# Three attention blocks with delta recurrence, memory attention and routed expert layers

A Trainium2 kernel in raw Bass, and a series of changes to it. Each change is traced through the code, then its result is given.

The kernel streams weight slots into two `raw` buffers, splits each into a high part on Activation and a low part on Vector, and lets the Tensor engine multiply them in three terms per product. Most projection results leave PSUM banks 4 to 7 for views of one shared SBUF arena, which successive phases carve up again with `at(kb, *shape)`. Early on, Activation copies bias vectors from PSUM into `vec_sb`, and Pool stores them to `bias_dram` with two DMAs that each add 16 to `vec_stored`. The recurrence, the attention units and the expert layers then run across Activation, Vector and Tensor. Since arena views overlap, named semaphores with cumulative counts are what order each reuse after the last access of the earlier view.

## The inputs

The reference program's inputs, by name, type and shape:

~~~text
x: float32 [1, 256, 1024]
mem: float32 [1, 256, 1024]
positions: int32 [1, 256]
attn_norm: float32 [1, 1024]
w_in: float32 [1, 1024, 2816]
da_q_norm: float32 [1, 2, 64]
da_k_norm: float32 [1, 2, 64]
da_lambda_q1: float32 [1, 64]
da_lambda_k1: float32 [1, 64]
da_lambda_q2: float32 [1, 64]
da_lambda_k2: float32 [1, 64]
da_subln: float32 [1, 128]
rw_mu: float32 [1, 1024]
rw_w0: float32 [1, 256]
rw_w2: float32 [1, 64, 256]
rw_a0: float32 [1, 256]
rw_a2: float32 [1, 64, 256]
rw_g2: float32 [1, 128, 256]
rw_k_k: float32 [1, 256]
rw_k_a: float32 [1, 256]
rw_r_k: float32 [1, 4, 64]
rw_gn_w: float32 [1, 256]
rw_gn_b: float32 [1, 256]
mem_norm: float32 [1, 1024]
w_mem_kv: float32 [1, 1024, 512]
mem_q_norm: float32 [1, 64]
mem_k_norm: float32 [1, 64]
w_out: float32 [1, 1024, 1024]
ffn_norm: float32 [1, 1024]
w_group_router: float32 [1, 1024, 4]
b_group_router: float32 [1, 4]
w_expert_router: float32 [1, 1024, 16]
b_expert_router: float32 [1, 16]
w_e_gate: float32 [1, 16, 1024, 512]
w_e_up: float32 [1, 16, 1024, 512]
w_e_down: float32 [1, 16, 512, 1024]
norm_g_2: float32 [2, 3, 1024]
final_g_2: float32 [1024]
rel_bias_table_2: float32 [32, 16]
ffn_w1_2: float32 [2, 2, 1024, 2816]
ffn_w3_2: float32 [2, 2, 1024, 2816]
ffn_w2_2: float32 [2, 2, 2816, 1024]
hyb_w_in_2: float32 [1, 1024, 2856]
hyb_cq_g_2: float32 [1, 256]
hyb_wq_b_2: float32 [1, 256, 512]
hyb_wq_idx_2: float32 [1, 256, 256]
hyb_w_out_2: float32 [1, 1024, 1024]
swa_w_in_2: float32 [1, 1024, 1280]
swa_sinks_2: float32 [1, 16]
swa_w_out_2: float32 [1, 1024, 1024]
~~~

## The kernel

This version passes the check below. Parts that the changes do not touch are left out, as marked.

~~~python
from contextlib import ExitStack
import numpy as np
import concourse.bass as bass
from concourse import mybir
F32 = mybir.dt.float32
F32R = mybir.dt.float32r
I32 = mybir.dt.int32
ALU = mybir.AluOpType
ACT = mybir.ActivationFunctionType
AX = mybir.AxisListType
P = 128
S = 256
T = S // P
D = 1024
KD = D // P
HD = 64
SLOT_TILES = 3
SLOT = KD * SLOT_TILES * P
GU = 2 * KD * P
BIG = 1e30
GONE = -3e38
D_FF, D_EXPERT, N_EXPERTS = 2816, 512, 16
FF_TILES = D_FF // P
EXPERT_TILES = D_EXPERT // P
MOE_TILES = N_EXPERTS * EXPERT_TILES
N_RW, N_QKV, N_MEM, N_OUT, N_HYB, N_SWA = 3, 5, 2, 3, 8, 4
# ... lines 27 to 39 left out
N_SLOTS = FFD0 + FF_TILES
PCOL = {}
# ... lines 42 to 45 left out
PCOLS = sum(n for _, n in PCOL.values())
PROW = {}
for _name, _n in (("gn_w", 256), ("gn_b", 256), ("final_g", 1024), ("b_router", 20), ("sinks", 16)):
    PROW[_name] = sum(n for _, n in PROW.values()), _n
PROWS = sum(n for _, n in PROW.values())
SMALLW = {}
for _name, _n in (("w2a2", 256), ("g2", 256), ("wq", 1536), ("router", 160)):
    SMALLW[_name] = sum(n for _, n in SMALLW.values()), _n
SMALLWS = sum(n for _, n in SMALLW.values())
LEVELS = (1, 2, 4, 8, 16, 32, 64)
CONSTS = {}
# ... lines 57 to 59 left out
CONSTW = sum(n for _, n in CONSTS.values())
DA_SLOPES = [2.0 ** (-8.0 * (h + 1) / 4) for h in range(4)]
KAPPA = float(np.exp(-0.5))
LAM_INIT = 0.8 - 0.6
RMS_EPS = 1e-6
RW_GN_EPS = 64e-5
def block_program(nc, wstream, x_in, mem_in, pos_in, pos_cols_in, pcol_in, prow_in, smallw_in, const_in, table_in, bias_lookup_in,
                  bias_dram, out):
    ctx = ExitStack()
    with ctx:
        def sb(name, shape, dt=F32):
            return ctx.enter_context(nc.sbuf_tensor(name, shape, dt))
        sems = {}
        def S_(name):
            if name not in sems:
                sems[name] = ctx.enter_context(nc.semaphore(name))
            return sems[name]
# ... lines 77 to 92 left out
        ps = ctx.enter_context(nc.psum_tensor("ps", [P, 8, 512], F32))
        def at(kb, *shape):
            n = int(np.prod(shape))
            o = int(kb * 256)
            assert o + n <= arena_kb * 256
            v = arena[:, o:o + n]
            names = "abcd"[:len(shape)]
            if len(shape) > 1:
                v = v.rearrange(f"p ({' '.join(names)}) -> p {' '.join(names)}", **dict(zip(names[1:], shape[1:])))
            return v
        def part(table, of, name):
            o, n = table[name]
            return of[:, o:o + n]
        def pc(name):
            return part(PCOL, pcol, name)
        def pr(name):
            return part(PROW, prow, name)
        def cst(name):
            return part(CONSTS, const, name)
        def sw(name):
            return part(SMALLW, smallw, name)
        ident = cst("ident")
        taken = [0]
        def stats(n):
            o = taken[0]
            taken[0] += n
            assert taken[0] <= 256
            return stat[:, o:o + n]
# ... lines 121 to 124 left out
        nsink = stats(8).rearrange("p (r m) -> p r m", m=2)
        esink = stats(8).rearrange("p (r m) -> p r m", m=2)
        den = stats(8).rearrange("p (r m) -> p r m", m=2)
        rden = stats(4).rearrange("p (r m) -> p r m", m=2)
        nlam1 = stats(1)
        lamp = stats(2)
        lame = stats(2)
        nlam = stats(1)
        qgain = stats(1)
        mqgain = stats(1)
        mixgain = stats(8)
        onegain = stats(8)
        hss = stats(48)
        hrs = stats(48)
        fac = stats(2)
        mid = stats(4)
        nmid = stats(4)
        m8 = stats(8)
        widx = stats(16).rearrange("p (t h) -> p t h", t=2)
        rw_st = stats(16)
        rw_st2 = stats(16)
        mixed = at(0, T, D)
        scaled = at(8, T, D)
        rw_c, rw_d, rw_x = at(8, KD, S), at(16, KD, S), at(24, KD, S)
        RW_BASE = 32
        two = {name: at(RW_BASE + 2 * i, 2, S) for i, name in enumerate(
            ("sig", "cum", "cumx", "a", "kk0", "sq", "kkn", "kp", "b", "tmp", "e0", "e1", "e2"))}
        rw_ar = at(58, 2, T, 2, P)
        rw_b, rw_k, rw_rk = at(62, 2, S), at(64, 2, S), at(66, 2, S)
        v_tok = at(68, T, S)
        b_tok, k_tok = at(70, S), at(71, S)
        g_tok = at(72, T, S)
        rw_tanh = at(74, S)
        rw_sg = at(75, S)
        rk_sum = at(76, T, 4)
        l1t, m1t, l2t, m2t = (at(8 + 4 * i, 8, P) for i in range(4))
        inv, invt, prod = (at(32 + 4 * i, 8, P) for i in range(3))
        levt = [at(44 + 4 * i, 8, P) for i in range(2)]
        rhs_sb, u_sb = at(24, 4, HD), at(25, 4, HD)
        s0 = at(26, 2, HD)
        y_sb, y_sq = at(28, T, 4, HD), at(30, T, 4, HD)
        qk = at(16, 2, T, 512)
        v_da = at(24, T, 512)
        qm = at(28, T, 256)
        mkv = at(30, T, 512)
        qkT = at(34, 2, 4, S)
        mqT, mkT = at(42, 2, S), at(44, 2, S)
        sq_buf = at(46, 2, T, 512)
        dist = at(54, T, S)
        se = at(66, 4, 2, S)
        pt = at(74, 2, 4, P)
        silu = at(0, 2, S)
        h32 = at(2, 2, S)
        gate_b = at(16, N_EXPERTS, S)
        rt_taken = [0]
        def rts(*shape):
            n = int(np.prod(shape))
            o = rt_taken[0]
            rt_taken[0] += n
            v = at(4, 1024)[:, o:o + n]
            return v if len(shape) == 1 else v.rearrange("p (a b) -> p a b", b=shape[1])
        rt_l, rt_em = rts(T, 20), rts(T, 16)
        rt_gm, rt_gx, rt_gs, rt_one = rts(T), rts(T, 4), rts(T), rts(T, 4)
        rt_m1, rt_m2, rt_h1, rt_h2, rt_t16 = rts(T), rts(T), rts(T, 16), rts(T, 16), rts(T, 16)
        rt_rank, rt_d21, rt_e21, rt_w1, rt_w2, rt_ps = rts(T), rts(T), rts(T), rts(T), rts(T), rts(T)
        rt_gate = rts(T, 16)
        zb = at(16, 16, 3 * P)
        h_qaT, h_kaT, h_qbT, h_kbT = (at(40 + 4 * i, 4, S) for i in range(4))
        h_va, h_vb = at(56, T, 512), at(60, T, 512)
        bz = at(8, 2, 2, S)
        cq, cqsq, cqT, qiT, kiT = at(66, T, S), at(68, T, S), at(70, 2, S), at(74, 2, S), at(12, S)
        relu = at(66, 4, 2, S)
        sc, scw, smask = at(13, T, S), at(15, S), at(64, T, S)
        s_qT, s_kT, s_v = at(40, 8, S), at(48, 2, S), at(50, T, P)
        vec_sb = at(40, 2, 512)
        tab, oh = at(44, 16), at(45, 2, 512)
        def n_dest(view, c):
            return lambda t, w: view[:, t, c:c + w]
        projections = {}
        for i in range(N_RW):
            projections[RW0 + i] = [("T", rw_c[:, 3 * i + j, :]) for j in range(3) if 3 * i + j < KD]
        flat = [("N", qk[:, 0], 128 * j) for j in range(4)] + [("N", qk[:, 1], 128 * j) for j in range(4)]
        flat += [("N", v_da, 128 * j) for j in range(4)] + [("N", qm, 128 * j) for j in range(2)]
        for i in range(N_QKV):
            projections[QKV0 + i] = flat[3 * i:3 * i + 3]
        flat = [("N", mkv, 128 * j) for j in range(4)]
        for i in range(N_MEM):
            projections[MEM0 + i] = flat[3 * i:3 * i + 3]
        for base in (OUT0, HOUT0, SOUT0):
            flat = [("N", x_res, 128 * j) for j in range(8)]
            for i in range(N_OUT):
                projections[base + i] = flat[3 * i:3 * i + 3]
        flat = [("T", v[:, j, :]) for v in (h_qaT, h_kaT, h_kbT) for j in range(4)] + [("T", kiT)]
        flat += [("N", cq, 0), ("N", cq, 128)] + [("N", v, 128 * j) for v in (h_va, h_vb) for j in range(4)]
        flat += [("W", widx, 0)]
        for i in range(N_HYB):
            projections[HYB0 + i] = flat[3 * i:3 * i + 3]
        flat = [("T", s_qT[:, j, :]) for j in range(8)] + [("T", s_kT[:, j, :]) for j in range(2)] + [("N", s_v, 0)]
        for i in range(N_SWA):
            projections[SWA0 + i] = flat[3 * i:3 * i + 3]
        proj_order = sorted(projections)
        proj_index = {n: i for i, n in enumerate(proj_order)}
        evac_until = lambda n: proj_index[n] + 1
        def psum_places(n):
            pair = 4 + 2 * (proj_index[n] % 2)
            tiles = projections[n]
            n_first = [j for j, it in enumerate(tiles) if it[0] != "T"]
            at_n = len(n_first) * P
            places, col = [], [at_n, at_n]
            k = 0
            for j, it in enumerate(tiles):
                if it[0] != "T":
                    c = (j - n_first[0]) * P
                    places.append((j, it, [ps[:, pair + t, c:c + P] for t in range(T)]))
                else:
                    b = k % 2 if col[k % 2] + S <= 512 else 1 - k % 2
                    places.append((j, it, [ps[:, pair + b, col[b]:col[b] + S]]))
                    col[b] += S
                    k += 1
            return pair, n_first, places
        units = []
        for h in range(4):
            for t in range(T):
                units.append(dict(kind="da", t=t, nk=t + 1, h=h, q=qkT[:, 0, h], k=qkT[:, 1, h]))
        for j in range(2):
            for t in range(T):
                units.append(dict(kind="mem", t=t, nk=T, q=mqT[:, j], k=mkT[:, j], col=768 + 128 * j,
                                  v=lambda m, kb, j=j: mkv[:, kb, 256 + 128 * j + 64 * m:256 + 128 * j + 64 * m + 64]))
        for kind, qv, kv, vv, col in (("a", h_qaT, h_kaT, h_va, 0), ("b", h_qbT, h_kbT, h_vb, 512)):
            for j in range(4):
                for t in range(T):
                    units.append(dict(kind=kind, t=t, nk=t + 1, q=qv[:, j], k=kv[:, j], col=col + 128 * j,
                                      z=zb[:, (0 if kind == "a" else 8) + 2 * j:(0 if kind == "a" else 8) + 2 * j + 2,
                                           P * (1 - t):P * 2],
                                      v=lambda m, kb, j=j, vv=vv: vv[:, kb, 128 * j + 64 * m:128 * j + 64 * m + 64]))
        for j in range(8):
            for t in range(T):
                units.append(dict(kind="c", t=t, nk=t + 1, q=s_qT[:, j], k=s_kT[:, j // 4], col=128 * j, j=j,
                                  z=zb[:, 2 * j:2 * j + 2, P * (1 - t):P * 2],
                                  v=lambda m, kb, j=j: s_v[:, kb, 64 * (j // 4):64 * (j // 4) + 64]))
        ATT1, ATT2, ATT3, ATT4 = (0, 12), (12, 20), (20, 28), (28, 44)
        DA_UNITS = 8
        def g_of(i):
            return pc("norm_g")[:, 8 * i:8 * i + 8]
        norms = [
            dict(src=None, gain=pc("attn_norm"), norm=True), dict(src=None, gain=pc("mem_norm"), norm=True),
            dict(src=mixed, gain=mixgain, norm=False), dict(src=x_res, gain=pc("ffn_norm"), norm=True),
            dict(src=x_res, gain=g_of(0), norm=True), dict(src=x_res, gain=g_of(1), norm=True),
            dict(src=mixed, gain=onegain, norm=False), dict(src=x_res, gain=g_of(2), norm=True),
# ... lines 274 to 281 left out
        def plus(value, i, per):
            return value if i is None else i * per + value
# ... lines 284 to 295 left out
            def load(i, slot):
                sp.dma_start(raw[:, slot, :], wstream[i]).then_inc(S_(f"raw_full{slot}"), 16)
# ... lines 298 to 314 left out
        def _(pool):
# ... lines 316 to 323 left out
            for v in range(2):
                row = vec_sb[0:16, v, P - 1:P]
                pool.dma_start(bias_dram[v], bass.AP(row.tensor, row.offset, [list(row.ap[0]), [-1, P], [1, 3 * P]])
                               ).then_inc(S_("vec_stored"), 16)
            pool.wait_ge(S_("l1t_ready"), 2)
            pool.wait_ge(S_("elem_done"), 1)
# ... lines 330 to 335 left out
            pool.dma_start(mem_sb[:, :, :], mem_in.rearrange("(t p) d -> p t d", p=P)).then_inc(S_("mem_loaded"), 16)
            pool.wait_ge(S_("vec_stored"), 32)
            pool.wait_ge(S_("y_added"), 1)
            pool.dma_start(zb, bias_dram[0].rearrange("h p c -> p h c")).then_inc(S_("bias_loaded"), 16)
# ... lines 340 to 353 left out
        def _(act):
            step = [0]
            def link(ins):
                step[0] += 1
                ins.then_inc(S_("act_step"), 1)
                act.wait_ge(S_("act_step"), step[0])
            def split_hi(n, part_, i=None, per=0):
                slot = n % 2
                lo, hi = (0, GU) if part_ == "gu" else (GU, SLOT)
                if n >= 2:
                    act.wait_ge(S_(f"{part_}_used"), plus(n - 1, i, per))
                act.wait_ge(S_(f"raw_full{slot}"), plus(16 * (n // 2 + 1), i, 8 * per))
                nc.scalar.activation(w_hi[:, slot, lo:hi], raw[:, slot, lo:hi], ACT.Copy).then_inc(
                    S_(f"hi_{part_}"), 1)
            def proj(n, evacuate=True):
                if n + 1 < N_SLOTS:
                    split_hi(n + 1, "gu")
                    split_hi(n + 1, "d")
                if not evacuate:
                    return
                act.wait_ge(S_("d_used"), n + 1)
                pair, n_first, places = psum_places(n)
                last = None
                groups = []
                for j, it, views in places:
                    if it[0] == "T":
                        groups.append((it[1], views[0]))
                    elif it[0] == "W":
                        groups += [(it[1][:, t, :], views[t][:, 0:8]) for t in range(T)]
                    else:
                        groups += [(it[1][:, t, it[2]:it[2] + P], views[t]) for t in range(T)]
                for dst, src in groups:
                    last = nc.scalar.activation(dst, src, ACT.Copy)
                last.then_inc(S_("evacuated"), 1)
            def norm(c, wait=None):
                n = norms[c]
                if wait:
                    act.wait_ge(S_(wait[0]), wait[1])
                if n["norm"]:
                    if c:
                        act.wait_ge(S_("xs_ready"), normed[c])
                    for t in range(T):
                        ins = nc.scalar.activation(scaled[:, t, :], n["src"][:, t, :], ACT.Square,
                                                   accum_out=ssq[:, t:t + 1])
                    link(ins)
                    nc.scalar.activation(std, ssq, ACT.Sqrt, bias=RMS_EPS, scale=1.0 / D).then_inc(S_("std_ready"), 1)
                for q in range(4):
                    act.wait_ge(S_("tr_ready"), 4 * c + q + 1)
                    for k in (2 * q, 2 * q + 1):
                        ins = nc.scalar.activation(xT_hi[:, k, :], ps[:, 4 + q, S * (k % 2):S * (k % 2) + S],
                                                   ACT.Copy, scale=n["gain"][:, k:k + 1])
                    ins.then_inc(S_("xt_hi"), 1)
            def exp_unit(u):
                un = units[u]
                w = un["nk"] * P
                act.wait_ge(S_("att_max"), u + 1)
                for m in range(2):
                    ins = nc.scalar.activation(se[:, u % 4, m, 0:w], se[:, u % 4, m, 0:w], ACT.Exp,
                                               bias=nmax[:, u % 4, m:m + 1], accum_out=den[:, u % 4, m:m + 1])
                if un["kind"] == "c":
                    ins = nc.scalar.activation(esink[:, u % 4], nsink[:, u % 4], ACT.Exp)
                ins.then_inc(S_("att_exp"), 1)
            def evac_unit(u):
                un = units[u]
                nb = un["nk"] * (1 if un["kind"] == "da" else 2)
                act.wait_ge(S_("att_tr"), u + 1)
                if u >= 2:
                    act.wait_ge(S_("att_pv"), u - 1)
                nc.scalar.activation(pt[:, u % 2, 0:nb].rearrange("p b t -> p (b t)"), ps[:, 4 + u % 2, 0:nb * P],
                                     ACT.Copy).then_inc(S_("att_pt"), 1)
            def attention(u0, u1):
                for i in range(u0, u1 + 3):
                    if i < u1:
                        exp_unit(i)
                    if u0 <= i - 2 < u1:
                        evac_unit(i - 2)
            def feed_forward(n0, tiles, f0):
                def tile(f, i=None, per=0):
                    n = n0 + f
                    if n + 1 < N_SLOTS:
                        split_hi(n + 1, "gu", i, per)
                    act.wait_ge(S_("gu_used"), plus(n + 1, i, per))
                    if f0 + f >= 2:
                        act.wait_ge(S_("h_ready"), plus(f0 + f - 1, i, per))
                    nc.scalar.activation(silu[:, f % 2, :], ps[:, 4 + f % 2, 0:S], ACT.Silu).then_inc(
                        S_("silu_ready"), 1)
                    if n + 1 < N_SLOTS:
                        split_hi(n + 1, "d", i, per)
                ff_loop(act, tile, tiles)
            act.dma_start(x_res[:, :, :], x_in.rearrange("(t p) d -> p t d", p=P)).then_inc(S_("x_loaded"), 16)
            act.dma_start(const[:, :], const_in).then_inc(S_("const_loaded"), 16)
            act.dma_start(pcol[:, :], pcol_in).then_inc(S_("pcol_loaded"), 16)
            split_hi(0, "gu")
            split_hi(0, "d")
            act.wait_ge(S_("const_loaded"), 16)
            act.wait_ge(S_("pcol_loaded"), 16)
            act.wait_ge(S_("setup_done"), 1)
            norm(0, ("x_loaded", 16))
            act.wait_ge(S_("lam_sum"), 1)
            nc.scalar.activation(lame, ps[:, 0, 0:2], ACT.Exp).then_inc(S_("lam_exp"), 1)
            act.wait_ge(S_("vec_psum"), 1)
            nc.scalar.activation(vec_sb[0:16].rearrange("p v j -> p (v j)"),
                                 ps[0:16, 1:3, :].rearrange("p v j -> p (v j)"), ACT.Copy).then_inc(S_("vec_ready"), 1)
            act.wait_ge(S_("vec_stored"), 32)
            for n in range(RW0, QKV0):
                proj(n)
            act.wait_ge(S_("rw_mixed"), 1)
            nc.scalar.activation(rw_tanh[0:64, :], rw_x[0:64, 6, :], ACT.Tanh)
            nc.scalar.activation(rw_sg, rw_x[:, 7, :], ACT.Sigmoid).then_inc(S_("rw_act_in"), 1)
            act.wait_ge(S_("rw_lora"), 1)
            for j in range(2):
                nc.scalar.activation(two["sig"][:, j, :], ps[:, 0, S * j:S * j + S], ACT.Sigmoid, bias=pc("w0")[:, j:j + 1])
            for j in range(2):
                ins = nc.scalar.activation(two["a"][:, j, :], ps[:, 1, S * j:S * j + S], ACT.Sigmoid,
                                           bias=pc("a0")[:, j:j + 1])
            ins.then_inc(S_("rw_sig"), 1)
            act.wait_ge(S_("rw_kksum"), 1)
            nc.scalar.activation(two["sq"].rearrange("p j s -> p (j s)"), ps[:, 3, :], ACT.Sqrt).then_inc(S_("rw_kknorm"), 1)
            nc.scalar.activation(g_tok.rearrange("p t s -> p (t s)"), ps[:, 2, :], ACT.Copy).then_inc(S_("g_ready"), 1)
            act.wait_ge(S_("rw_cum"), 1)
            for j in range(2):
                for c in range(T):
                    w = slice(P * c, P * c + P)
                    q = 2 * j + c
                    nc.scalar.activation(two["e1"][:, j, w], two["cum"][:, j, w], ACT.Exp, scale=-KAPPA,
                                         bias=mid[:, q:q + 1])
                    nc.scalar.activation(two["e2"][:, j, w], two["cum"][:, j, w], ACT.Exp, scale=KAPPA,
                                         bias=nmid[:, q:q + 1])
                    nc.scalar.activation(two["e0"][:, j, w], two["cumx"][:, j, w], ACT.Exp, scale=-KAPPA,
                                         bias=mid[:, q:q + 1])
            nc.scalar.activation(fac, fac, ACT.Exp, scale=-KAPPA).then_inc(S_("rw_exp"), 1)
            act.wait_ge(S_("rw_tok"), 1)
            nc.scalar.activation(v_tok.rearrange("p t s -> p (t s)"), ps[:, 4, :], ACT.Copy)
            nc.scalar.activation(b_tok, ps[:, 5, 0:S], ACT.Copy)
            nc.scalar.activation(k_tok, ps[:, 5, S:2 * S], ACT.Copy)
            nc.scalar.activation(rk_sum.rearrange("p t h -> p (t h)"), ps[:, 6, 0:8], ACT.Copy).then_inc(S_("tok_ready"), 1)
            for c in range(T):
                act.wait_ge(S_("rw_gram"), c + 1)
                for i in range(2):
                    ins = nc.scalar.activation(
                        l1t[:, 4 * c + i:4 * c + 4:2, :],
                        ps[:, i, :].rearrange("p (j a t) -> p j a t", j=2, a=2)[:, :, 0, :], ACT.Copy)
                ins.then_inc(S_("l1t_ready"), 1)
            for i in range(len(LEVELS) - 1):
                act.wait_ge(S_("inv_prod"), i + 1)
                if i:
                    act.wait_ge(S_("inv_mm"), i)
                nc.scalar.activation(prod[:, 0:4].rearrange("p u t -> p (u t)"), ps[:, 0, :], ACT.Copy).then_inc(
                    S_("prod_ready"), 1)
            act.wait_ge(S_("rw_var"), 1)
            nc.scalar.activation(rw_st[:, 8:16], rw_st2[:, 0:8], ACT.Sqrt, bias=RW_GN_EPS, scale=1.0 / HD).then_inc(
                S_("rw_gnstd"), 1)
            act.wait_ge(S_("rw_y"), 1)
            for n in range(QKV0, MEM0):
                proj(n)
            norm(1, ("mem_loaded", 16))
            for n in range(MEM0, OUT0):
                proj(n)
            act.wait_ge(S_("head_ss"), 1)
            nc.scalar.activation(hss, hss, ACT.Sqrt, bias=RMS_EPS, scale=1.0 / HD).then_inc(S_("head_std"), 1)
            act.wait_ge(S_("qk_tr"), 1)
            for b in range(4):
                ins = nc.scalar.activation(qkT[:, b // 2, 2 * (b % 2):2 * (b % 2) + 2, :].rearrange("p h s -> p (h s)"),
                                           ps[:, 4 + b, :], ACT.Copy, scale=qgain if b < 2 else pc("da_k"))
            ins.then_inc(S_("qk_ready"), 1)
            act.wait_ge(S_("qk_tr"), 2)
            nc.scalar.activation(mqT.rearrange("p j s -> p (j s)"), ps[:, 0, :], ACT.Copy, scale=mqgain)
            nc.scalar.activation(mkT.rearrange("p j s -> p (j s)"), ps[:, 1, :], ACT.Copy, scale=pc("mem_k")).then_inc(
                S_("qk_ready"), 1)
            attention(*ATT1)
            act.wait_ge(S_("head_ss"), 2)
            nc.scalar.activation(hss[:, 0:8], hss[:, 0:8], ACT.Sqrt, bias=RMS_EPS, scale=1.0 / P).then_inc(
                S_("head_std"), 1)
            norm(2)
            for n in range(OUT0, MOE0):
                proj(n, evacuate=False)
            norm(3, ("evacuated", evac_until(MOE0 - 1)))
            act.wait_ge(S_("route_top"), 1)
# ... lines 532 to 584 left out
        def _(dve):
            step = [0]
            tt, ts, stt = nc.vector.tensor_tensor, nc.vector.tensor_scalar, nc.vector.scalar_tensor_tensor
            def link(ins):
                step[0] += 1
                ins.then_inc(S_("dve_step"), 1)
                dve.wait_ge(S_("dve_step"), step[0])
            def split_lo(n, part_, i=None, per=0):
                slot = n % 2
                lo, hi = (0, GU) if part_ == "gu" else (GU, SLOT)
                dve.wait_ge(S_(f"hi_{part_}"), plus(n + 1, i, per))
                tt(w_lo[:, slot, lo:hi], raw[:, slot, lo:hi], w_hi[:, slot, lo:hi].bitcast(F32), ALU.subtract
                   ).then_inc(S_(f"lo_{part_}"), 1)
            def proj(n, residual=False):
                if n + 1 < N_SLOTS:
                    split_lo(n + 1, "gu")
                    split_lo(n + 1, "d")
                if residual:
                    dve.wait_ge(S_("d_used"), n + 1)
                    pair, n_first, places = psum_places(n)
                    w = len(places) * P
                    c = places[0][1][2]
                    for t in range(T):
                        ins = tt(x_res[:, t, c:c + w], ps[:, pair + t, 0:w], x_res[:, t, c:c + w], ALU.add)
                    ins.then_inc(S_("evacuated"), 1)
# ... lines 610 to 647 left out
            def combine_unit(u):
                w, r = units[u]["nk"] * P, u % 4
                dve.wait_ge(S_("att_exp"), u + 1)
                link(nc.vector.reciprocal(rden[:, u % 2], den[:, r]))
                link(tt(nlam1, rden[:, u % 2, 1:2], nlam, ALU.mult))
                link(ts(se[:, r, 0, 0:w], se[:, r, 0, 0:w], rden[:, u % 2, 0:1], None, ALU.mult))
                stt(se[:, r, 0, 0:w], se[:, r, 1, 0:w], nlam1, se[:, r, 0, 0:w], ALU.mult, ALU.add).then_inc(
                    S_("att_comb"), 1)
# ... lines 656 to 669 left out
            def attention(u0, u1):
                for i in range(u0, u1 + 3):
                    if i < u1:
                        max_unit(i)
                    if u0 <= i - 1 < u1 and units[i - 1]["kind"] == "da":
                        combine_unit(i - 1)
                    if u0 <= i - 3 < u1:
                        out_unit(i - 3)
# ... lines 678 to 770 left out
            for c in range(T):
                dve.wait_ge(S_("rw_gram"), c + 1)
                for a_bank, i in ((2, 0), (2, 1), (0, 0), (0, 1)):
                    u = slice(4 * c + i, 4 * c + 4, 2)
                    if (a_bank, i) == (0, 0):
                        dve.wait_ge(S_("l1t_ready"), c + 1)
                    def masked(dst, bank, a, mask):
                        src = ps[:, bank, :].rearrange("p (j a t) -> p j a t", j=2, a=2)[:, :, a, :]
                        return tt(dst[:, u, :], src, cst(mask).unsqueeze(1).broadcast_to([P, 2, P]), ALU.mult)
                    if a_bank == 2:
                        masked(l2t, 2 + i, 0, "strict_t")
                        masked(m2t, 2 + i, 1, "lower_t")
                        tt(inv[:, u, :], ps[:, 4 + i, 0:2 * P].rearrange("p (j t) -> p j t", j=2),
                           cst("level1").unsqueeze(1).broadcast_to([P, 2, P]), ALU.mult)
                    else:
                        ins = masked(m1t, i, 1, "lower_t")
                ins.then_inc(S_("gram_masked"), 1)
            dve.wait_ge(S_("gram_masked"), T)
            eye8 = ident.unsqueeze(1).broadcast_to([P, 8, P])
            tt(inv, eye8, inv, ALU.subtract)
            dve.wait_ge(S_("l1t_ready"), 2)
            link(tt(invt, l1t, cst("level_t")[:, 0:P].unsqueeze(1).broadcast_to([P, 8, P]), ALU.mult))
            tt(invt, eye8, invt, ALU.subtract).then_inc(S_("inv_ready"), 1)
            for i in range(len(LEVELS) - 1):
                dve.wait_ge(S_("inv_prod"), i + 1)
                if i:
                    dve.wait_ge(S_("inv_mm"), i)
                nc.vector.tensor_copy(prod[:, 4:8].rearrange("p u t -> p (u t)"), ps[:, 1, :]).then_inc(
                    S_("prod_ready"), 1)
                dve.wait_ge(S_("inv_mm"), i + 1)
                for mat, bank in ((inv, 2), (invt, 4)):
                    for g in range(2):
                        v = mat[:, 4 * g:4 * g + 4].rearrange("p u t -> p (u t)")
                        ins = tt(v, v, ps[:, bank + g, :], ALU.subtract)
                ins.then_inc(S_("inv_ready"), 1)
            for c in range(T):
                dve.wait_ge(S_("rw_rhs"), c + 1)
                for i in range(2):
                    ins = nc.vector.tensor_copy(rhs_sb[:, i:4:2, :], ps[:, i, 0:2 * HD].rearrange("p (j e) -> p j e", j=2))
                ins.then_inc(S_("rhs_ready"), 1)
                dve.wait_ge(S_("rw_u"), c + 1)
                ts(u_sb, ps[:, 2, 0:4 * HD].rearrange("p (h e) -> p h e", h=4), -1.0, None, ALU.mult).then_inc(
                    S_("u_ready"), 1)
                if c == 0:
                    dve.wait_ge(S_("rw_state"), 1)
                    for j in range(2):
                        for i in range(2):
                            o = slice(HD * i, HD * i + HD)
                            ins = ts(s0[o, j, :], ps[o, 3, HD * (2 * j + i):HD * (2 * j + i) + HD], fac[o, j:j + 1], None,
                                     ALU.mult)
                    ins.then_inc(S_("s0_ready"), 1)
                dve.wait_ge(S_("rw_out"), c + 1)
                for i in range(2):
                    ins = nc.vector.tensor_copy(y_sb[:, c, i:4:2, :], ps[:, 4 + i, 0:2 * HD].rearrange("p (j e) -> p j e", j=2))
                ins.then_inc(S_("rw_y_out"), 1)
            dve.wait_ge(S_("rw_y_out"), T)
            ys = y_sb.rearrange("p t h e -> p (t h) e")
            y2 = y_sq.rearrange("p t h e -> p (t h) e")
            m_, v2_ = rw_st[:, 0:8], rw_st2[:, 0:8]
            link(nc.vector.tensor_reduce(m_, ys, AX.X, ALU.add))
            link(ts(m_, m_, 1.0 / HD, None, ALU.mult))
            link(tt(ys, ys, m_.unsqueeze(2).broadcast_to([P, 8, HD]), ALU.subtract))
            link(tt(y2, ys, ys, ALU.mult))
            nc.vector.tensor_reduce(v2_, y2, AX.X, ALU.add).then_inc(S_("rw_var"), 1)
            dve.wait_ge(S_("rw_gnstd"), 1)
            link(nc.vector.reciprocal(rw_st2[:, 8:16], rw_st[:, 8:16]))
            link(tt(ys, ys, rw_st2[:, 8:16].unsqueeze(2).broadcast_to([P, 8, HD]), ALU.mult))
            yt = y_sb.rearrange("p t h e -> p t (h e)")
            dve.wait_ge(S_("prow_loaded"), 16)
            link(tt(yt, yt, pr("gn_w").unsqueeze(1).broadcast_to([P, T, S]), ALU.mult))
            tt(y2, v_tok.rearrange("p t (h e) -> p (t h) e", h=4),
               rk_sum.rearrange("p t h -> p (t h)").unsqueeze(2).broadcast_to([P, 8, HD]), ALU.mult)
            link(tt(yt, yt, pr("gn_b").unsqueeze(1).broadcast_to([P, T, S]), ALU.add))
            link(tt(ys, ys, y2, ALU.add))
            tt(mixed[:, :, 512:768], yt, g_tok, ALU.mult).then_inc(S_("rw_y"), 1)
            for n in range(QKV0, MEM0):
                proj(n)
            norm(1)
            for n in range(MEM0, OUT0):
                proj(n)
            dve.wait_ge(S_("pos_loaded"), 32)
            for t in range(T):
                nc.vector.tensor_copy(dist[:, t, :], posi[:, 0:S])
            link(nc.vector.tensor_copy(rstd, posi[:, S:S + T]))
            for t in range(T):
                stt(dist[:, t, :], dist[:, t, :], rstd[:, t:t + 1], cst("causal")[:, S * t:S * t + S], ALU.subtract,
                    ALU.add)
            dve.wait_ge(S_("evacuated"), evac_until(OUT0 - 1))
            qk2 = qk.rearrange("p a t c -> p (a t c)")
            sq2 = sq_buf.rearrange("p a t c -> p (a t c)")
            link(tt(sq2, qk2, qk2, ALU.mult))
            link(nc.vector.tensor_reduce(hss[:, 0:32], sq2.rearrange("p (g e) -> p g e", e=HD), AX.X, ALU.add))
            mk = mkv[:, :, 0:S]
            tt(sq_buf[:, 0, :, 0:S], qm, qm, ALU.mult)
            link(tt(sq_buf[:, 1, :, 0:S], mk, mk, ALU.mult))
            for a in range(2):
                ins = nc.vector.tensor_reduce(hss[:, 32 + 8 * a:40 + 8 * a].rearrange("p (t g) -> p t g", t=T),
                                              sq_buf[:, a, :, 0:S].rearrange("p t (g e) -> p t g e", e=HD), AX.X, ALU.add)
            ins.then_inc(S_("head_ss"), 1)
            dve.wait_ge(S_("head_std"), 1)
            link(nc.vector.reciprocal(hrs, hss))
            qkg = qk2.rearrange("p (g e) -> p g e", e=HD)
            tt(qkg, qkg, hrs[:, 0:32].unsqueeze(2).broadcast_to([P, 32, HD]), ALU.mult).then_inc(S_("qk_scaled"), 1)
            for v, o in ((qm, 32), (mk, 40)):
                for t in range(T):
                    vg = v[:, t, :].rearrange("p (g e) -> p g e", e=HD)
                    ins = tt(vg, vg, hrs[:, o + 4 * t:o + 4 * t + 4].unsqueeze(2).broadcast_to([P, 4, HD]), ALU.mult)
            ins.then_inc(S_("qk_scaled"), 1)
            attention(*ATT1)
            dve.wait_ge(S_("att_out"), ATT1[1])
            o_da = mixed[:, :, 0:512]
            link(tt(sq_buf[:, 0], o_da, o_da, ALU.mult))
            nc.vector.tensor_reduce(hss[:, 0:8], sq_buf[:, 0].rearrange("p t (g e) -> p (t g) e", e=P), AX.X, ALU.add
                                    ).then_inc(S_("head_ss"), 1)
            dve.wait_ge(S_("head_std"), 2)
            link(nc.vector.reciprocal(hrs[:, 0:8], hss[:, 0:8]))
            for t in range(T):
                vg = mixed[:, t, 0:512].rearrange("p (g e) -> p g e", e=P)
                ins = tt(vg, vg, hrs[:, 4 * t:4 * t + 4].unsqueeze(2).broadcast_to([P, 4, P]), ALU.mult)
            ins.then_inc(S_("mixed_ready"), 1)
            norm(2)
            for n in range(OUT0, MOE0):
                proj(n, residual=True)
            norm(3)
            dve.wait_ge(S_("route_psum"), 1)
            for t in range(T):
                ins = tt(rt_l[:, t, :], ps[:, t, 0:20], pr("b_router"), ALU.add)
            link(ins)
            grp, exps = rt_l[:, :, 0:4], rt_l[:, :, 4:20]
            def wide(v, n):
                return v.unsqueeze(2).broadcast_to([P, T, n])
            desc4, desc16 = (cst(f"desc{n}").rearrange("p (t n) -> p t n", t=T) for n in (4, 16))
            link(nc.vector.tensor_reduce(rt_gm, grp, AX.X, ALU.max))
            tt(rt_gx, grp, wide(rt_gm, 4), ALU.subtract)
            link(tt(rt_one, grp, wide(rt_gm, 4), ALU.is_equal))
            link(tt(rt_one, rt_one, desc4, ALU.mult))
            link(nc.vector.tensor_reduce(rt_rank, rt_one, AX.X, ALU.max))
            link(tt(rt_one, rt_one, wide(rt_rank, 4), ALU.is_equal))
            link(ts(rt_one, rt_one, 1.0, BIG, ALU.subtract, ALU.mult))
            for t in range(T):
                ins = tt(rt_em[:, t, :].rearrange("p (g e) -> p g e", g=4), exps[:, t, :].rearrange("p (g e) -> p g e", g=4),
                         rt_one[:, t, :].unsqueeze(2).broadcast_to([P, 4, 4]), ALU.add)
            link(ins)
            for m, hot in ((rt_m1, rt_h1), (rt_m2, rt_h2)):
                link(nc.vector.tensor_reduce(m, rt_em, AX.X, ALU.max))
                link(tt(hot, rt_em, wide(m, 16), ALU.is_equal))
                link(tt(hot, hot, desc16, ALU.mult))
                link(nc.vector.tensor_reduce(rt_rank, hot, AX.X, ALU.max))
                link(tt(hot, hot, wide(rt_rank, 16), ALU.is_equal))
# ... lines 920 to 993 left out
            def mm3(out_, stat_, mov, start, stop):
                mm(out_, stat_[0], mov[0], start=start, stop=False)
                a = mm(out_, stat_[0], mov[1], start=False, stop=False)
                b = mm(out_, stat_[1], mov[0], start=False, stop=stop)
                return a, b
            def flip(out_, in_):
                return nc.tensor.transpose(out_, in_, ident)
# ... lines 1001 to 1014 left out
            def proj(n):
                for s in ("hi_gu", "lo_gu", "hi_d", "lo_d"):
                    pe.wait_ge(S_(s), n + 1)
                q = proj_index[n]
                if q >= 2:
                    pe.wait_ge(S_("evacuated"), q - 1)
                pair, n_first, places = psum_places(n)
                s = n % 2
                wv = [w[:, s, :].rearrange("p (k c) -> p k c", k=KD) for w in (w_hi, w_lo)]
                jobs = []
                if n_first:
                    c0, w = n_first[0] * P, len(n_first) * P
                    for t in range(T):
                        jobs.append([(ps[:, pair + t, 0:w], [x[:, k, P * t:P * t + P] for x in (xT_hi, xT_lo)],
                                      [v[:, k, c0:c0 + w] for v in wv]) for k in range(KD)])
                for j, it, views in places:
                    if it[0] == "T":
                        jobs.append([(views[0], [v[:, k, P * j:P * j + P] for v in wv],
                                      [x[:, k, :] for x in (xT_hi, xT_lo)]) for k in range(KD)])
                for job in jobs:
                    for k, (o, st, mv) in enumerate(job):
                        a, b = mm3(o, st, mv, k == 0, k == KD - 1)
                a.then_inc(S_("gu_used"), 1)
                b.then_inc(S_("d_used"), 1)
# ... lines 1039 to 1073 left out
            def attention(u0, u1):
                for i in range(u0, u1 + 3):
                    if i < u1:
                        scores_unit(i)
                    if u0 <= i - 2 < u1:
                        trans_unit(i - 2)
                    if u0 <= i - 3 < u1:
                        pv_unit(i - 3)
# ... lines 1082 to 1306 left out
def _tiles(w, n):
    return [w[:, P * j:P * j + P].reshape(KD, P, P).transpose(1, 0, 2) for j in range(n)]
def _projection_slots(out, at, tiles):
    for i, tile in enumerate(tiles):
        view = out[at + i // SLOT_TILES].reshape(P, KD, SLOT_TILES * P)
        view[:, :, P * (i % SLOT_TILES):P * (i % SLOT_TILES) + P] = tile
def _ff_slots(out, at, gate, up, down):
    n = gate.shape[1] // P
    v = out[at:at + n]
    for g, w in enumerate((gate, up)):
        v[:, :, g * KD * P:(g + 1) * KD * P].reshape(n, P, KD, P)[...] = w.reshape(KD, P, n, P).transpose(2, 1, 0, 3)
    v[:, :, GU:] = down.reshape(n, P, D)
def _columns(a, n):
    return a.reshape(n, P).T
def _bucket(d):
    d = np.maximum(d, 0)
    large = 16 + (np.log(np.maximum(d, 1).astype(np.float32) / np.float32(16)) / np.float32(np.log(128.0))
                  * np.float32(16)).astype(np.int32)
    return np.where(d < 16, d, np.minimum(large, 31))
def _constants():
    c = np.zeros((P, CONSTW), np.float32)
    def put(name, v):
        o, n = CONSTS[name]
        c[:, o:o + n] = v
# ... lines 1331 to 1334 left out
    def level(m, row, col):
        return (row // (2 * m) == col // (2 * m)) & (row % (2 * m) >= m) & (col % (2 * m) < m)
# ... lines 1337 to 1343 left out
    put("desc16", np.tile(np.arange(16, 0, -1), T)[None, :])
    put("desc4", np.tile(np.arange(4, 0, -1), T)[None, :])
# ... lines 1346 to 1355 left out
def kernel(**inputs):
# ... lines 1357 to 1383 left out
    def put(name, v):
        at, n = PCOL[name]
        pcol[:v.shape[0], at:at + n] = v
# ... lines 1387 to 1412 left out
    for name, v in arrays.items():
        v = _np.ascontiguousarray(v)
        feed[f"in_{name}"] = v
        args.append(nc.dram_tensor(f"in_{name}", v.shape, _mybir.dt.from_np(v.dtype), kind="ExternalInput").ap())
    args.append(nc.dram_tensor("bias_tiles", (2, 16, P, 3 * P), F32, kind="Internal").ap())
    args.append(nc.dram_tensor("out", (S, D), F32, kind="ExternalOutput").ap())
# ... lines 1419 to 1422 left out
~~~

## The check

Each version is built for the chip and then run in the instruction-level simulator with its race detector on. The run must end, and the outputs must be finite and agree with the reference within bounds. A version can fail by a data race (a PSUM bank conflict among them), a semaphore race, a deadlock, NaN or inf, wrong values, a read of memory that it has not written, or a refusal by the build. The simulator fills memory that was never written with NaN and refuses most reads of bytes that still belong to an earlier tile.

## Change 1, to the kernel above

~~~diff
--- before.py
+++ after.py
@@ -196,7 +196,7 @@
         relu = at(66, 4, 2, S)
         sc, scw, smask = at(13, T, S), at(15, S), at(64, T, S)
         s_qT, s_kT, s_v = at(40, 8, S), at(48, 2, S), at(50, T, P)
-        vec_sb = at(40, 2, 512)
+        vec_sb = at(0, 2, 512)
         tab, oh = at(44, 16), at(45, 2, 512)
         def n_dest(view, c):
             return lambda t, w: view[:, t, c:c + w]
@@ -454,7 +454,7 @@
             act.wait_ge(S_("vec_psum"), 1)
             nc.scalar.activation(vec_sb[0:16].rearrange("p v j -> p (v j)"),
                                  ps[0:16, 1:3, :].rearrange("p v j -> p (v j)"), ACT.Copy).then_inc(S_("vec_ready"), 1)
-            act.wait_ge(S_("vec_stored"), 32)
+            act.wait_ge(S_("vec_stored"), 16)
             for n in range(RW0, QKV0):
                 proj(n)
             act.wait_ge(S_("rw_mixed"), 1)
@@ -842,6 +842,7 @@
                rk_sum.rearrange("p t h -> p (t h)").unsqueeze(2).broadcast_to([P, 8, HD]), ALU.mult)
             link(tt(yt, yt, pr("gn_b").unsqueeze(1).broadcast_to([P, T, S]), ALU.add))
             link(tt(ys, ys, y2, ALU.add))
+            dve.wait_ge(S_("vec_stored"), 32)
             tt(mixed[:, :, 512:768], yt, g_tok, ALU.mult).then_inc(S_("rw_y"), 1)
             for n in range(QKV0, MEM0):
                 proj(n)
~~~

The change moves `vec_sb` from arena offset 40 to 0, lowers the Activation wait on `vec_stored` from 32 to 16, and adds a Vector wait for 32 before the `mixed[:, :, 512:768]` write. Two things are to be checked: whether every write over `vec_sb`'s new bytes follows both `bias_dram` stores, and whether a wait for 16 is well defined while two DMAs increment `vec_stored`.

`vec_sb = at(0, 2, 512)` covers arena floats 0 to 1023. The two stores read floats 0 to 510 and 512 to 1022. Of the printed views, `mixed`, `silu` and `h32` share these bytes, and the first printed write over them to run is `tt(mixed[:, :, 512:768], yt, g_tok, ALU.mult)`, whose t = 0 part hits floats 512 to 767. Vector issues it behind `dve.wait_ge(S_("vec_stored"), 32)`. Two increments of 16 make 32, so both reads have ended there and this place holds.

Pool issues both stores in `for v in range(2):` with no wait in the loop body, and each carries an increment of 16 on `vec_stored`. The Trainium skill, page "DMA: Bandwidth & Descriptors", states that all 16 engines of a Pool-issued DMA post +1 separately, and that a second DMA in flight can help fill a threshold meant for the first.

`act.wait_ge(S_("vec_stored"), 16)` therefore does not name one store. No bytes depend on it, since the overwrite waits for 32, so a chip would not be harmed; the check still counts the ambiguous wait as a semaphore race.

Verdict: it fails with a semaphore race.

Result: the version failed with a semaphore race.

~~~text
SemaphoreRace: Activation (I-172) waits for semaphore $111 vec_stored >= 16, which can be met by Pool (I-100) (incremented it to 16) and also by Pool (I-101) (incremented it to 32): on hardware the wait may pass after either.
~~~

## Change 2, to the kernel above

~~~diff
--- before.py
+++ after.py
@@ -196,7 +196,7 @@
         relu = at(66, 4, 2, S)
         sc, scw, smask = at(13, T, S), at(15, S), at(64, T, S)
         s_qT, s_kT, s_v = at(40, 8, S), at(48, 2, S), at(50, T, P)
-        vec_sb = at(40, 2, 512)
+        vec_sb = at(0, 2, 512)
         tab, oh = at(44, 16), at(45, 2, 512)
         def n_dest(view, c):
             return lambda t, w: view[:, t, c:c + w]
@@ -454,7 +454,6 @@
             act.wait_ge(S_("vec_psum"), 1)
             nc.scalar.activation(vec_sb[0:16].rearrange("p v j -> p (v j)"),
                                  ps[0:16, 1:3, :].rearrange("p v j -> p (v j)"), ACT.Copy).then_inc(S_("vec_ready"), 1)
-            act.wait_ge(S_("vec_stored"), 32)
             for n in range(RW0, QKV0):
                 proj(n)
             act.wait_ge(S_("rw_mixed"), 1)
@@ -842,6 +841,7 @@
                rk_sum.rearrange("p t h -> p (t h)").unsqueeze(2).broadcast_to([P, 8, HD]), ALU.mult)
             link(tt(yt, yt, pr("gn_b").unsqueeze(1).broadcast_to([P, T, S]), ALU.add))
             link(tt(ys, ys, y2, ALU.add))
+            dve.wait_ge(S_("vec_stored"), 32)
             tt(mixed[:, :, 512:768], yt, g_tok, ALU.mult).then_inc(S_("rw_y"), 1)
             for n in range(QKV0, MEM0):
                 proj(n)
~~~

The change moves `vec_sb` from arena offset 40 to 0 and replaces the Activation wait for `vec_stored` at 32 with a Vector wait before the `mixed[:, :, 512:768]` write. Two things are to be checked: whether that write is the first to reuse `vec_sb`'s new bytes, and whether nothing after the removed wait on Activation depends on the stores having finished.

The new `vec_sb` is arena floats 0 to 1023, shared with `mixed = at(0, T, D)`, `silu = at(0, 2, S)` and `h32 = at(2, 2, S)`. Vector's printed recurrence writes to the arena ahead of the `mixed` line go to `m1t` at 12 and views above it. Activation, from its copy into `vec_sb` to `act.wait_ge(S_("rw_y"), 1)`, writes arena views at 8 or above, such as `rw_c`, `l1t` and `prod`. Its `silu` writes come behind that wait, and `rw_y` is incremented by the `mixed[:, :, 512:768]` write itself. That write is the first printed reuse, and Vector holds it until 16 + 16 = 32.

After the removed line, `proj` copies from PSUM banks 4 to 7 into `rw_c`, floats 2048 to 4095. `prod` at 40 and `two["sq"]` at 42 no longer touch `vec_sb`. `bias_dram[0]` is loaded into `zb` by Pool behind its own `pool.wait_ge(S_("vec_stored"), 32)`.

The copy that increments `vec_ready` is already issued, and Pool's loop precedes its wait for `l1t_ready`, so Vector's wait closes no circle.

Verdict: it passes the check.

Result: the version passed the check.

## Change 3, on top of change 2

~~~diff
--- before.py
+++ after.py
@@ -454,6 +454,7 @@
             act.wait_ge(S_("vec_psum"), 1)
             nc.scalar.activation(vec_sb[0:16].rearrange("p v j -> p (v j)"),
                                  ps[0:16, 1:3, :].rearrange("p v j -> p (v j)"), ACT.Copy).then_inc(S_("vec_ready"), 1)
+            act.wait_ge(S_("vec_stored"), 32)
             for n in range(RW0, QKV0):
                 proj(n)
             act.wait_ge(S_("rw_mixed"), 1)
@@ -841,7 +842,6 @@
                rk_sum.rearrange("p t h -> p (t h)").unsqueeze(2).broadcast_to([P, 8, HD]), ALU.mult)
             link(tt(yt, yt, pr("gn_b").unsqueeze(1).broadcast_to([P, T, S]), ALU.add))
             link(tt(ys, ys, y2, ALU.add))
-            dve.wait_ge(S_("vec_stored"), 32)
             tt(mixed[:, :, 512:768], yt, g_tok, ALU.mult).then_inc(S_("rw_y"), 1)
             for n in range(QKV0, MEM0):
                 proj(n)
~~~

The change moves the wait for `vec_stored` at 32 from Vector, before the `mixed[:, :, 512:768]` write, back to Activation, before its first `proj`, with `vec_sb` at arena offset 0. Two things are to be checked: whether Vector reaches that write only after a semaphore increment Activation issues behind its wait, and whether the stores need nothing Activation issues later.

Activation's `act.wait_ge(S_("vec_stored"), 32)` now stands ahead of all its later instructions. One of these is the Sqrt into `rw_st[:, 8:16]`, the printed increment of `rw_gnstd`. Vector issues `dve.wait_ge(S_("rw_gnstd"), 1)` before the reciprocal and the multiplies that lead to `tt(mixed[:, :, 512:768], yt, g_tok, ALU.mult)`. The t = 0 part of that write covers floats 512 to 767, which the second store reads.

The order is a chain: two stores add 16 each, 32 lets Activation past its wait, the Sqrt then increments `rw_gnstd`, and only then does Vector go on to the write. Later Vector writes to `mixed[:, t, 0:512]` follow on the same queue, and Activation's own `silu` writes follow its wait.

The stores read what Activation's copy into `vec_sb` wrote, and that copy carries the `vec_ready` increment and is issued just before the wait. Pool's `for v in range(2):` loop stands ahead of `pool.wait_ge(S_("l1t_ready"), 2)`, a count that Activation raises only later. The stores thus reach 32 with no help from `proj`, and no circle forms.

Verdict: it passes the check.

Result: the version passed the check.

## Change 4, to the kernel above

~~~diff
--- before.py
+++ after.py
@@ -454,7 +454,6 @@
             act.wait_ge(S_("vec_psum"), 1)
             nc.scalar.activation(vec_sb[0:16].rearrange("p v j -> p (v j)"),
                                  ps[0:16, 1:3, :].rearrange("p v j -> p (v j)"), ACT.Copy).then_inc(S_("vec_ready"), 1)
-            act.wait_ge(S_("vec_stored"), 32)
             for n in range(RW0, QKV0):
                 proj(n)
             act.wait_ge(S_("rw_mixed"), 1)
@@ -842,6 +841,7 @@
                rk_sum.rearrange("p t h -> p (t h)").unsqueeze(2).broadcast_to([P, 8, HD]), ALU.mult)
             link(tt(yt, yt, pr("gn_b").unsqueeze(1).broadcast_to([P, T, S]), ALU.add))
             link(tt(ys, ys, y2, ALU.add))
+            dve.wait_ge(S_("vec_stored"), 32)
             tt(mixed[:, :, 512:768], yt, g_tok, ALU.mult).then_inc(S_("rw_y"), 1)
             for n in range(QKV0, MEM0):
                 proj(n)
~~~

The change leaves `vec_sb` at arena offset 40 and moves the wait for `vec_stored` at 32 from Activation, before its first `proj`, to Vector, before the `mixed[:, :, 512:768]` write. Two things are to be checked: whether the new wait precedes every Vector write over `vec_sb`'s bytes, and whether Activation's writes to `two["sq"]` and `prod` are ordered after both `bias_dram` stores.

`vec_sb = at(40, 2, 512)` is floats 10240 to 11263. In `two`, `kk0` starts at 32 + 2 * 4 = 40 and `sq` at 42, and `prod` also starts at 32 + 4 * 2 = 40. The stores read floats 10240 to 10750 and 10752 to 11262. Vector's `nc.vector.tensor_copy(prod[:, 4:8]...` writes floats 10752 to 11263 in the `LEVELS` loop, ahead of the new wait on its own queue. `prod` overlays `kk0`, so `kk0`, on the first store's rows, is in use earlier still. The new wait comes too late for these bytes.

Activation now runs from the copy into `vec_sb` straight to `proj`, then writes `two["sq"]` behind `rw_kksum` and `prod[:, 0:4]` behind `inv_prod`. Of the remaining printed waits for `vec_stored`, Pool's follows `l1t_ready` reaching 2, which Activation raises after `two["sq"]`. Vector's follows `rw_gnstd`, raised after both writes.

Neither wait can order the `two["sq"]` write. The recurrence may overwrite `vec_sb`, first at `kk0`, while Pool's DMAs still read it: a data race.

Verdict: it fails with a data race.

Result: the version failed with a data race.

~~~text
RaceCondition: Single-core race (core 0)
WRITE(arena) without proper synchronization with prior op READ(arena) that updates vec_stored to 16, but this WRITE only waited on vec_stored >= 0. The prior op is SDMA packets on SWDGE queue 0 (qPoolDynamic) engines 0,1,2,3,4,5,6,7,8,9,10,11,12,13,14,15 (#6 on engine 0).
Prior Instruction I-100 :  PL DMACopy wait:S[vec_ready]>=1 out=[dt.float32@bias_tiles_set:[[384, 2048], [1, 1], [1, 384]]] in=[dt.float32@arena_set+10367:[[19968, 16], [-1, 128], [1, 384]]] queue=qPoolDynamic mode=Copy oob_is_err=True cce_op=AluOpType.bypass single_packet=False ant_dge_precooked=False  update:S[vec_stored]+=16
[cut]
~~~
